# A change to a kernel

A Trainium2 kernel in raw Bass. Each change is traced through the code before it is run; then its result is given, and at the end why.

## The inputs

From the reference program:

~~~python
D_MODEL = 1024
BATCH = 1
SEQ = 1024
DEPTH = 1
PLE_DIM = 256
D_MIX = D_MODEL
GLA_WIDTH = D_MIX // 2
GDN_WIDTH = D_MIX - GLA_WIDTH
GLA_HEADS = 4
GLA_DV = GLA_WIDTH // GLA_HEADS
GLA_DK = GLA_DV // 2
GLA_GATE_RANK = 16
GLA_GATE_NORM = 16.0
GDN_HEADS = 4
GDN_DK = GDN_WIDTH // GDN_HEADS
GDN_DV = GDN_WIDTH // GDN_HEADS
GDN_QKV = 2 * GDN_HEADS * GDN_DK + GDN_HEADS * GDN_DV
CONV_WIDTH = 4
CHUNK = 64
N_EXPERTS = 32
TOP_K = 4
D_FF = D_MODEL
SWIGLU_LIMIT = 7.0
SWIGLU_ALPHA = 1.702
MOE_BLOCK = 128
EPS = 1e-6
IN_SPLITS = (GLA_HEADS * GLA_DK, GLA_HEADS * GLA_DK, GLA_WIDTH, GLA_WIDTH, GLA_GATE_RANK,
             GDN_QKV, GDN_WIDTH, GDN_HEADS, GDN_HEADS)
D_IN = 2 * GLA_HEADS * GLA_DK + 2 * GLA_WIDTH + GLA_GATE_RANK + GDN_QKV + GDN_WIDTH + 2 * GDN_HEADS
kernel_name = 'hybrid_gla_gdn_moe_ple_block'
_drawn_inputs = setup_inputs
def setup_inputs(seed: int = 0) -> dict:
    key = jax.random.key(seed)
    ks = jax.random.split(key, 24)
    f32 = jnp.float32
    def nrm(k, shape, scale):
        return jax.random.normal(k, shape, f32) * scale
    def gain(k, shape):
        return 1.0 + 0.02 * jax.random.normal(k, shape, f32)
    dt = jnp.exp(jax.random.uniform(ks[9], (DEPTH, GDN_HEADS), f32, math.log(1e-3), math.log(1e-1)))
    return {
        'x': nrm(ks[0], (BATCH, SEQ, D_MODEL), 1.0),
        'p': nrm(ks[1], (DEPTH, BATCH, SEQ, PLE_DIM), 1.0),
        'g_mix': gain(ks[2], (DEPTH, D_MODEL)),
        'w_in': nrm(ks[3], (DEPTH, D_MODEL, D_IN), D_MODEL ** -0.5),
        'w_gla_gate': nrm(ks[4], (DEPTH, GLA_GATE_RANK, GLA_HEADS * GLA_DK), GLA_GATE_RANK ** -0.5),
        'b_gla_gate': nrm(ks[5], (DEPTH, GLA_HEADS * GLA_DK), 0.1),
        'g_gla_out': gain(ks[6], (DEPTH, GLA_DV)),
        'w_conv': nrm(ks[7], (DEPTH, CONV_WIDTH, GDN_QKV), CONV_WIDTH ** -0.5),
        'gdn_a_log': jnp.log(jax.random.uniform(ks[8], (DEPTH, GDN_HEADS), f32, 1.0, 16.0)),
        'gdn_dt_bias': dt + jnp.log(-jnp.expm1(-dt)),
        'g_gdn_out': gain(ks[10], (DEPTH, GDN_DV)),
        'w_out': nrm(ks[11], (DEPTH, D_MIX, D_MODEL), D_MIX ** -0.5),
        'g_moe': gain(ks[12], (DEPTH, D_MODEL)),
        'w_router': nrm(ks[13], (DEPTH, D_MODEL, N_EXPERTS), D_MODEL ** -0.5),
        'b_router': nrm(ks[14], (DEPTH, N_EXPERTS), 0.01),
        'w_gate_up': nrm(ks[15], (DEPTH, N_EXPERTS, D_MODEL, 2 * D_FF), D_MODEL ** -0.5),
        'b_gate_up': nrm(ks[16], (DEPTH, N_EXPERTS, 2 * D_FF), 0.01),
        'w_down': nrm(ks[17], (DEPTH, N_EXPERTS, D_FF, D_MODEL), D_FF ** -0.5),
        'b_down': nrm(ks[18], (DEPTH, N_EXPERTS, D_MODEL), 0.01),
        'g_ple_in': gain(ks[19], (DEPTH, D_MODEL)),
        'w_ple_gate': nrm(ks[20], (DEPTH, D_MODEL, D_MODEL), D_MODEL ** -0.5),
        'w_ple_proj': nrm(ks[21], (DEPTH, PLE_DIM, D_MODEL), PLE_DIM ** -0.5),
        'g_ple_post': gain(ks[22], (DEPTH, D_MODEL)),
        'g_final': gain(ks[23], (D_MODEL,)),
    }
def setup_inputs(seed=0):
    import zlib
    import numpy as np
    out = dict(_drawn_inputs(seed))
    spreads = {}
    factors = {'b_gate_up': 8.0,
     'b_down': 8.0,
     'g_ple_in': 21.683,
     'g_ple_post': 21.101,
     'g_final': 8.476}
    for name, (base, spread) in spreads.items():
        noise = np.random.default_rng([zlib.crc32(name.encode()), seed]).standard_normal(out[name].shape)
        drawn = base * np.exp(spread * noise) if base else spread * noise
        out[name] = jnp.asarray(drawn.astype(out[name].dtype))
    for name, factor in factors.items():
        out[name] = (out[name] * factor).astype(out[name].dtype)
    return out
~~~

## The kernel

This version passes the check below. Parts that the changes do not touch are left out, as marked.

~~~python
from contextlib import ExitStack, contextmanager
import numpy as np
import concourse.bass as bass
from concourse import mybir
F32 = mybir.dt.float32
F32R = mybir.dt.float32r
BF16 = mybir.dt.bfloat16
I32 = mybir.dt.int32
U32 = mybir.dt.uint32
ALU = mybir.AluOpType
ACT = mybir.ActivationFunctionType
AX = mybir.AxisListType
P = 128
T, D = 1024, 1024
NT, KT = T // P, D // P
C = 64
NC = T // C
NH = 4
GK = 64
# ... lines 20 to 22 left out
HALF = 512
C_GQK, C_GV, C_GR, C_GLR, C_QKV, C_DZ, C_DAB = 0, 512, 1024, 1536, 1552, 3088, 3600
NQKV = 12
# ... lines 26 to 31 left out
LEVELS = 6
K_ID, K_TRI, K_CHUNK, K_HALF, K_STRICT, K_ONES, K_LEVEL = 0, 128, 256, 384, 640, 768, 896
# ... lines 34 to 65 left out
    def sem(name):
        sems.append(nc.alloc_semaphore(name=f"{stage}_{name}"))
        return sems[-1]
# ... lines 69 to 71 left out
def project(nc, g, sem):
# ... lines 73 to 76 left out
    BANKS, RING_W = 4, 3
# ... lines 78 to 80 left out
    with ExitStack() as ph:
        def sb(name, shape, dt=F32):
            return ph.enter_context(nc.sbuf_tensor(name, shape, dt))
        n_hi, n_lo = sb("n_hi", [P, KT, T], F32R), sb("n_lo", [P, KT, T], F32R)
        w = sb("w_in_pieces", [P, 2, D])
        w_hi, w_lo = sb("w_in_hi", [P, RING_W, D], F32R), sb("w_in_lo", [P, RING_W, D], F32R)
        work = sb("project_work", [P, 6, T + 4])
# ... lines 88 to 90 left out
        ps = ph.enter_context(nc.psum_tensor("project_psum", [P, 8, HALF], F32))
# ... lines 92 to 102 left out
        ident = g.k[:, K_ID:K_ID + P]
# ... lines 104 to 107 left out
        acc = [work[:, 2 + i, 0:T] for i in range(2)]
        sg = work[:, 4, 0:T]
        sq = [work[:, 5, 0:T], work[:, 4, 0:T]]
        rt = [work[:, 2, 0:T], work[:, 3, 0:T]]
        rows = [work[:, i, 0:HALF] for i in range(2)]
# ... lines 113 to 142 left out
        def _(pool):
            for n, u in enumerate(BACK):
                i, h = UNITS[u]
                kind, j = KINDS[i]
                if kind == "gv":
# ... lines 148 to 152 left out
                with nc.allow_non_contiguous_dma(reason="the 128 columns of one head"):
                    pool.dma_start(dst.rearrange("(t p) d -> p t d", p=P)[:, 4 * h:4 * h + 4, j * P:(j + 1) * P],
                                   rows[n % 2].rearrange("p (t c) -> p t c", t=4)).then_inc(rows_out[n % 2], 16)
# ... lines 156 to 158 left out
        def _(pe):
# ... lines 160 to 169 left out
            def unit(u):
                i, h = UNITS[u]
                bank, cols = 2 + u % BANKS, slice(h * HALF, (h + 1) * HALF)
# ... lines 173 to 176 left out
                mm = split_product(pe, ps[:, bank, :], lambda k: w_hi[:, i % RING_W, k * P:(k + 1) * P], lambda k: w_lo[:, i % RING_W, k * P:(k + 1) * P],
                                   lambda k: n_hi[:, k, cols], lambda k: n_lo[:, k, cols], KT)
                mm.then_inc(unit_done, 1)
            def turn_dab():
                pe.wait_ge(emptied, last_unit[4] + 1)
                for t in range(NT):
                    mm = pe.transpose(ps[:, 7, 8 * t:8 * t + 8], g.glrT[32:40, t * P:(t + 1) * P], g.k[32:40, K_ID + 32:K_ID + 40])
# ... lines 184 to 204 left out
            pe.transpose(ps[:, 2, 0:R_END], par_rows[:], g.k[0:R_END, K_ID:K_ID + R_END]).then_inc(par_turned, 1)
# ... lines 206 to 222 left out
        def _(act):
# ... lines 224 to 264 left out
            def keep_back(n):
# ... lines 266 to 268 left out
                if n < 2 * NH:
                    if n >= 2:
                        act.wait_ge(rows_out[n % 2], 16 * (n // 2))
                    act.copy(rows[n % 2], ps[:, 6 + n % 2, :]).then_inc(gv_kept, 1)
# ... lines 273 to 277 left out
            for u, (i, h) in enumerate(UNITS):
# ... lines 279 to 281 left out
                cols = slice(h * HALF, (h + 1) * HALF)
                if kind == "gqk":
                    act.activation(g.gqkT[:, j, cols], src, ACT.Copy,
                                   scale=GK ** -0.5 if j < 2 else 1.0).then_inc(emptied, 1)
                elif kind == "small":
                    act.copy(g.glrT[:, cols], src[0:40, :]).then_inc(emptied, 1)
# ... lines 288 to 321 left out
        def _(dve):
            dve.memset(g.eps[:], EPS).then_inc(g.setup_done, 1)
            def keep_lo(t):
                for q in range(2):
                    ks, cols = slice(4 * q, 4 * q + 4), slice(t * P, (t + 1) * P)
                    dve.wait_ge(n_hi_done, 2 * t + q + 1)
                    dve.tensor_tensor(n_lo[:, ks, cols], ps[:, q, :].rearrange("p (k c) -> p k c", k=4), n_hi[:, ks, cols].bitcast(F32),
                                      ALU.subtract).then_inc(norm_ready, 1)
            def split(i):
                dve.wait_ge(w_hi_done, i + 1)
                dve.tensor_tensor(w_lo[:, i % RING_W], w[:, i % 2], w_hi[:, i % RING_W].bitcast(F32), ALU.subtract).then_inc(w_lo_done, 1)
# ... lines 333 to 355 left out
            for j in range(NQKV):
                for tap in range(TAPS):
                    col = g.par[:, R_CONV + tap * NQKV + j:R_CONV + tap * NQKV + j + 1]
                    seen = raw[j % 2][:, tap:tap + T]
# ... lines 360 to 375 left out
            def gate_product(m):
# ... lines 377 to 379 left out
                dve.tensor_tensor(rows[n % 2], ps[:, 6 + n % 2, :], gsig[n % 2], ALU.mult).then_inc(gate_kept, 1)
# ... lines 381 to 391 left out
def w_in_pieces(w_in):
    small = np.zeros((D, P), np.float32)
    small[:, 0:16], small[:, 32:40] = w_in[0, :, C_GLR:C_GLR + 16], w_in[0, :, C_DAB:C_DAB + 8]
    cols = [w_in[0, :, C_GQK:C_GQK + HALF], small, w_in[0, :, C_QKV:C_QKV + NQKV * P], w_in[0, :, C_GV:C_GV + HALF],
            w_in[0, :, C_GR:C_GR + HALF], w_in[0, :, C_DZ:C_DZ + HALF]]
    return np.ascontiguousarray(np.concatenate(cols, axis=1).reshape(KT, P, -1, P).transpose(2, 1, 0, 3).reshape(-1, P, D))
def gla(nc, g, sem):
    STEPS = [("diag", p) for p in range(2)] + [(l, p) for l in range(LEVELS) for p in range(2)]
    with ExitStack() as ph:
        def sb(name, shape, dt=F32):
# ... lines 402 to 408 stand in the diff
        qe = sb("gla_q_decayed", [P, NH, T])
        kdn = sb("gla_k_decayed", [P, NT, 2 * P])
        S = sb("gla_states", [P, 2, NC, P])
        dec = sb("gla_chunk_decay", [P, 2, NC])
        stat = sb("gla_stat", [P, 2, NT, NH])
        gate = sb("gla_gate_in", [P, 2, HALF])
        on = sb("gla_out_normed", [P, 2, HALF])
        one = sb("gla_one", [P, 1])
# ... lines 417 to 431 stand in the diff
            sp.dma_start(g.gv[:], g.gv_dram.rearrange("(t p) d -> p t d", p=P)).then_inc(gv_in, 16)
            for t in range(NT):
                if t >= 2:
                    sp.wait_ge(normed, NH * (t - 1))
                sp.dma_start(gate[:, t % 2, :], g.gates_dram[0].rearrange("(t p) d -> t p d", p=P)[t]).then_inc(gate_in[t % 2], 16)
        @block.gpsimd
        def _(pool):
# ... lines 439 to 450 stand in the diff
            for p in range(2):
                for h in range(2):
                    pe.matmul(ps[:, 4 + 2 * p + h, :], w_gate[:, p * P:(p + 1) * P], g.glrT[0:16, h * HALF:(h + 1) * HALF],
                              start=True, stop=True).then_inc(pre, 1)
            for n, (level, p) in enumerate(STEPS):
                if n == 1:
                    pe.wait_ge(logs, 2)
                    pe.wait_ge(low, 2)
# ... lines 459 to 478 stand in the diff
                mm.then_inc(k_turned, 1)
            for c in range(NC - 1):
                t, r = c // 2, c % 2
                rows = slice(C * r, C * (r + 1))
                if c == 0:
                    pe.wait_ge(k_natural, 4)
                    pe.wait_ge(gv_in, 16)
                if c >= 4:
                    pe.wait_ge(state_done, 2 * (c - 3))
                for h in range(NH):
                    p, e = h // 2, h % 2
                    mm = pe.matmul(ps[GK * e:GK * (e + 1), c % 4, p * P:(p + 1) * P], kdn[rows, t, p * P + GK * e:p * P + GK * (e + 1)],
                                   g.gv[rows, t, h * P:(h + 1) * P], start=True, stop=True)
# ... lines 492 to 497 left out
                    mm = pe.transpose(ps[:, 6 + t % 2, h * P:(h + 1) * P], on[:, t % 2, h * P:(h + 1) * P], ident)
                mm.then_inc(o_turned, 1)
            for t in range(NT):
                if t >= 1:
                    pe.wait_ge(state_done, 2 * min(2 * t + 1, NC - 1))
                else:
                    pe.wait_ge(state_done, 2)
                    pe.wait_ge(qe_done, 4)
                if t >= 2:
# ... lines 507 to 515 stand in the diff
                if t >= 1:
                    turn_out(t - 1)
            turn_out(NT - 1)
        @block.scalar
        def _(act):
            act.wait_ge(prep, 1)
            for p in range(2):
                act.wait_ge(pre, 2 * p + 2)
                src = ps[:, 4 + 2 * p:6 + 2 * p, :].rearrange("p a c -> p (a c)")
                act.activation(dist[:, p, :], src, ACT.Abs, bias=g.par[:, R_BG + p:R_BG + p + 1]).then_inc(act_pre, 1)
                act.wait_ge(act_pre, 3 * p + 1)
                act.activation(dist[:, p, :], dist[:, p, :], ACT.Exp, scale=-1.0).then_inc(act_pre, 1)
                act.wait_ge(act_pre, 3 * p + 2)
# ... lines 529 to 538 stand in the diff
                act.activation(dist[:, p, :], b[:, p, :], ACT.Exp, scale=1.0 / 16).then_inc(chunk_exp, 1)
            act.activation(dec[:], b[:].rearrange("p a (c i) -> p a c i", i=C)[:, :, :, C - 1], ACT.Exp, scale=1.0 / 16).then_inc(chunk_exp, 1)
            for p in range(2):
                act.wait_ge(last_dist, p + 1)
                act.activation(Q[:, p, :], Q[:, p, :], ACT.Exp, scale=1.0 / 16).then_inc(chunk_exp, 1)
            for t in range(NT):
                act.wait_ge(out_done, t + 1)
                for h in range(NH):
                    act.activation(dist[:, 0, h * P:(h + 1) * P], ps[:, 4 + t % 2, h * P:(h + 1) * P], ACT.Square,
                                   accum_out=stat[:, 0, t, h:h + 1]).then_inc(squares, 1)
                act.wait_ge(squares, NH * (t + 1))
                act.activation(stat[:, 1, t, :], stat[:, 0, t, :], ACT.Sqrt, scale=1.0 / P, bias=g.eps[:, 0:1]).then_inc(roots, 1)
                if t >= 1:
                    act.wait_ge(o_turned, t)
                    act.activation(g.mixA[:, :, (t - 1) * P:t * P], ps[:, 6 + (t - 1) % 2, :].rearrange("p (h c) -> p h c", h=NH),
                                   ACT.Copy, scale=g.par[:, R_GLA:R_GLA + 1]).then_inc(o_kept, 1)
            act.wait_ge(o_turned, NT)
            act.activation(g.mixA[:, :, (NT - 1) * P:T], ps[:, 6 + (NT - 1) % 2, :].rearrange("p (h c) -> p h c", h=NH),
                           ACT.Copy, scale=g.par[:, R_GLA:R_GLA + 1]).then_inc(o_kept, 1)
        @block.vector
        def _(dve):
            reset = K[:, 0, :]
            dve.memset(one[:], 1.0).then_inc(prep, 1)
            dve.memset(reset, 1.0).then_inc(prep, 1)
            dve.wait_ge(prep, 2)
            dve.memset(reset.rearrange("p (c i) -> p c i", i=C)[:, :, 0:1], 0.0).then_inc(prep, 1)
            for p in range(2):
                dve.wait_ge(act_pre, 3 * p + 3)
                src = ps[:, 4 + 2 * p:6 + 2 * p, :].rearrange("p a c -> p (a c)")
                dve.tensor_scalar(Q[:, p, :], src, g.par[:, R_BG + p:R_BG + p + 1], 0.0, ALU.add, ALU.min).then_inc(low, 1)
                dve.wait_ge(low, p + 1)
                dve.tensor_tensor(Q[:, p, :], Q[:, p, :], dist[:, p, :], ALU.subtract).then_inc(logs, 1)
                dve.wait_ge(logs, p + 1)
# ... lines 572 to 613 stand in the diff
                dve.wait_ge(chunk_exp, p + 1)
                for e in range(2):
                    rows = slice(GK * e, GK * (e + 1))
                    dve.tensor_tensor(qe[rows, 2 * p + e, :], g.gqkT[rows, p, :], dist[rows, p, :], ALU.mult).then_inc(qe_done, 1)
                dve.wait_ge(chunk_exp, 4 + p)
                dve.tensor_tensor(K[:, p, :], g.gqkT[:, 2 + p, :], Q[:, p, :], ALU.mult).then_inc(kd_done, 1)
            for q in range(4):
                p, half = q // 2, q % 2
                dve.wait_ge(k_turned, q + 1)
                dve.tensor_copy(kdn[:, 4 * half:4 * half + 4, p * P:(p + 1) * P], ps[:, q, :].rearrange("p (t c) -> p t c", t=4)).then_inc(k_natural, 1)
            for c in range(NC - 1):
# ... lines 625 to 630 left out
            for t in range(NT):
# ... lines 632 to 637 left out
                for h in range(NH):
                    cols = slice(h * P, (h + 1) * P)
                    dve.scalar_tensor_tensor(out=on[:, t % 2, cols], in0=ps[:, 4 + t % 2, cols], scalar=stat[:, 1, t, h:h + 1],
                                             in1=gate[:, t % 2, cols], op0=ALU.mult, op1=ALU.mult).then_inc(normed, 1)
def delta(nc, g, sem):
    with ExitStack() as ph:
        def sb(name, shape, dt=F32):
            return ph.enter_context(nc.sbuf_tensor("dn_" + name, shape, dt))
# ... lines 646 to 654 left out
        S = sb("state", [P, 2, G])
# ... lines 656 to 659 left out
        ps = ph.enter_context(nc.psum_tensor("dn_psum", [P, 8, HALF], F32))
        wT, u = E_, LT
        Y, GN, BETA, BN, EBN, KDS, BKE, SP, AB = range(9)
        ident, tri = g.k[:, K_ID:K_ID + P], g.k[:, K_TRI:K_TRI + P]
        def heads(ap):
            return ap.rearrange("p (h c) -> p h c", h=NH)
        def over(ap):
            return ap.unsqueeze(2).to_broadcast([P, NH, P])
# ... lines 668 to 670 left out
        scaled, rows_done, kq_done, kv_turned = sem("scaled_triangles"), sem("rows"), sem("kk_qk"), sem("kv_turned")
# ... lines 672 to 674 left out
        cut, x_done, x_kept, z_done, z_used, t_done, t_kept = (sem(n) for n in (
            "cut", "x_done", "x_kept", "z_done", "z_used", "inv_turned", "inv_kept"))
# ... lines 677 to 682 left out
        STEPS = [(l, t) for l in range(1, LEVELS) for t in range(NT)]
# ... lines 684 to 695 left out
        def _(pool):
            pool.memset(S[:, 0, :], 0.0).then_inc(s_zero, 1)
            for t in range(NT):
                pool.wait_ge(prod, 3 * t + 1)
                pool.tensor_tensor(heads(aqk[:, t, :]), heads(aqk[:, t, :]), tri.unsqueeze(1).to_broadcast([P, NH, P]), ALU.mult).then_inc(masked, 1)
# ... lines 701 to 703 left out
                pool.tensor_tensor(heads(tmp[:, 5, :]), heads(LT[:, t, :]), g.k[:, K_LEVEL:K_LEVEL + P].unsqueeze(1).to_broadcast([P, NH, P]),
                                   ALU.mult).then_inc(cut0, 1)
                pool.wait_ge(cut0, t + 1)
                pool.tensor_tensor(heads(inv_T[:, t, :]), ident.unsqueeze(1).to_broadcast([P, NH, P]), heads(tmp[:, 5, :]),
                                   ALU.subtract).then_inc(inv0, 1)
            for s, (l, t) in enumerate(STEPS):
# ... lines 710 to 714 left out
                mask = g.k[:, K_LEVEL + l * P:K_LEVEL + (l + 1) * P]
                pool.tensor_tensor(heads(tmp[:, s % 2, :]), heads(LT[:, t, :]), mask.unsqueeze(1).to_broadcast([P, NH, P]), ALU.mult).then_inc(cut, 1)
            for c in range(NC - 1):
# ... lines 718 to 724 left out
        def _(pe):
            def mm4(bank, lhs, rhs, **kw):
                for h in range(NH):
                    mm = pe.matmul(ps[:, bank, h * P:(h + 1) * P], lhs(h), rhs(h), start=True, stop=True)
# ... lines 729 to 734 left out
            for t in range(NT):
                cols = slice(t * P, (t + 1) * P)
# ... lines 737 to 745 left out
                mm4(KK, lambda h: g.qkvT[:, NH + h, cols], lambda h: g.qkvT[:, NH + h, cols]).then_inc(kq_done, 1)
                mm4(QK, lambda h: g.qkvT[:, NH + h, cols], lambda h: g.qkvT[:, h, cols]).then_inc(kq_done, 1)
# ... lines 748 to 750 left out
                for bank, at in ((KN, NH), (VN, 2 * NH)):
                    for h in range(NH):
                        mm = pe.transpose(ps[:, bank, h * P:(h + 1) * P], g.qkvT[:, at + h, cols], ident)
# ... lines 754 to 763 left out
            N = len(STEPS)
            for s in range(N + 2):
                if s < N:
                    l, t = STEPS[s]
                    pe.wait_ge(cut, s + 1)
# ... lines 769 to 775 left out
                if 1 <= s <= N:
                    q = s - 1
                    l, t = STEPS[q]
# ... lines 779 to 782 left out
                if s >= 2 and STEPS[s - 2][0] < LEVELS - 1:
                    q = s - 2
                    l, t = STEPS[q]
# ... lines 786 to 791 left out
            for t in range(NT):
                cols = slice(t * P, (t + 1) * P)
# ... lines 794 to 801 left out
                mm4(6 + t % 2, lambda h: part(inv_T[:, t, :], h), lambda h: g.qkvT[:, 2 * NH + h, cols]).then_inc(sol_done, 1)
# ... lines 803 to 809 left out
            for c in range(NC):
                t, r = c // 2, c % 2
                rows = slice(C * r, C * (r + 1))
                cols = slice(t * P + C * r, t * P + C * (r + 1))
# ... lines 814 to 823 left out
                for h in range(NH):
                    mm = pe.matmul(ps[rows, c % 2, h * P:(h + 1) * P], wT[:, t, h * P + C * r:h * P + C * (r + 1)], part(state, h),
# ... lines 826 to 829 left out
                for h in range(NH):
                    mm = pe.matmul(ps[rows, 4 + t % 2, h * P:(h + 1) * P], g.qkvT[:, h, cols], part(state, h),
                                   start=(h == 0), stop=False, skip_group_check=True)
                pe.wait_ge(delta_done, c + 1)
                if c < NC - 1:
                    if c >= 2:
                        pe.wait_ge(s_done, c - 1)
                    for h in range(NH):
                        mm = pe.matmul(ps[:, 2 + c % 2, h * P:(h + 1) * P], g.qkvT[rows, NH + h, t * P:(t + 1) * P],
                                       tmp[rows, t % 2, h * P:(h + 1) * P], start=True, stop=True)
# ... lines 840 to 842 left out
                if r == 1:
                    pe.wait_ge(masked, NT)
                    for h in range(NH):
                        mm = pe.matmul(ps[:, 4 + t % 2, h * P:(h + 1) * P], part(aqk[:, t, :], h), part(tmp[:, t % 2, :], h),
                                       start=False, stop=(h == NH - 1), skip_group_check=True)
# ... lines 848 to 851 left out
        def _(act):
# ... lines 853 to 855 left out
            act.activation(small[:, AB], small[:, Y], ACT.Abs).then_inc(soft, 1)
            act.wait_ge(soft, 2)
            act.activation(small[:, AB], small[:, AB], ACT.Exp, scale=-1.0).then_inc(soft, 1)
            act.wait_ge(soft, 3)
            act.activation(small[:, AB], small[:, AB], ACT.Ln, bias=one[:, 0:1]).then_inc(soft, 1)
            act.activation(par[:, 0, :], par[:, 0, :], ACT.Exp).then_inc(soft, 1)
            act.wait_ge(small_ready, 2)
            act.activation(small[:, EBN], small[:, BN], ACT.Exp).then_inc(small_exp, 1)
            act.activation(small[:, KDS], small[:, KDS], ACT.Exp).then_inc(small_exp, 1)
            act.activation(decS[:].rearrange("p r t h -> p (r t h)"), ps[:, 7, 64:128], ACT.Exp).then_inc(small_exp, 1)
            for t in range(NT):
# ... lines 867 to 869 left out
                act.activation(tmp[:, 2 + t % 2, :], ps[:, ROWS, :], ACT.Exp).then_inc(row_exp, 1)
                act.wait_ge(apart, NH * (t + 1))
                act.activation(E_[:, t, :], E_[:, t, :], ACT.Exp).then_inc(pair_exp, 1)
# ... lines 873 to 875 left out
                for h in range(NH):
                    act.activation(bk[:, t, h * P:(h + 1) * P], ps[:, KN, h * P:(h + 1) * P], ACT.Copy,
                                   scale=small[:, BKE, t, h:h + 1]).then_inc(nat_done, 1)
                    act.activation(g.qkvT[:, NH + h, t * P:(t + 1) * P], ps[:, KN, h * P:(h + 1) * P], ACT.Copy,
                                   scale=small[:, KDS, t, h:h + 1]).then_inc(nat_done, 1)
                act.wait_ge(kv_turned, 2 * t + 2)
                for h in range(NH):
                    act.activation(g.qkvT[:, 2 * NH + h, t * P:(t + 1) * P], ps[:, VN, h * P:(h + 1) * P], ACT.Copy,
                                   scale=small[:, BETA, t, h:h + 1]).then_inc(v_done, 1)
# ... lines 885 to 887 left out
            N = len(STEPS)
            for s in range(N + 2):
# ... lines 890 to 894 left out
                if s >= 2 and STEPS[s - 2][0] < LEVELS - 1:
                    q = s - 2
                    act.wait_ge(t_done, q + 1)
                    act.copy(inv[:, STEPS[q][1], :], ps[:, 4 + q % 2, :]).then_inc(t_kept, 1)
# ... lines 899 to 901 left out
            def keep_out(t):
                act.wait_ge(o_turned, t + 1)
                act.activation(g.mixB[:, :, t * P:(t + 1) * P], heads(ps[:, 6, :]), ACT.Copy, scale=g.par[:, R_GDN:R_GDN + 1]).then_inc(o_kept, 1)
            for t in range(NT):
# ... lines 906 to 910 left out
                act.activation(stat[:, 1, t, :], stat[:, 0, t, :], ACT.Sqrt, scale=1.0 / P, bias=g.eps[:, 0:1]).then_inc(roots, 1)
# ... lines 912 to 915 left out
        def _(dve):
            dve.memset(one[:], 1.0).then_inc(one_set, 1)
            dve.wait_ge(par_in, 32)
            dve.tensor_tensor(small[:, Y], g.dab[:, :, 0:NH], par[:, 1:2, :].to_broadcast([P, NT, NH]), ALU.add).then_inc(y_ready, 1)
# ... lines 920 to 922 left out
            dve.scalar_tensor_tensor(out=small[:, GN], in0=small[:, SP], scalar=-1.0, in1=par[:, 0:1, :].to_broadcast([P, NT, NH]),
# ... lines 924 to 927 left out
            dve.tensor_tensor(small[:, KDS].rearrange("p t h -> p (t h)"), ps[:, 7, 32:64], small[:, BN].rearrange("p t h -> p (t h)"),
                              ALU.subtract).then_inc(small_ready, 1)
# ... lines 930 to 932 left out
            def scale(t):
# ... lines 934 to 939 left out
            for t in range(NT):
                cols = slice(t * P, (t + 1) * P)
                dve.wait_ge(row_exp, t + 1)
                for h in range(NH):
                    dve.tensor_scalar(E_[:, t, h * P:(h + 1) * P], ps[:, ROWS, h * P:(h + 1) * P], small[:, BN, t, h:h + 1], 0.0,
                                      ALU.subtract, ALU.min).then_inc(apart, 1)
# ... lines 946 to 949 left out
                dve.tensor_tensor(g.qkvT[:, 0:NH, cols], g.qkvT[:, 0:NH, cols], heads(tmp[:, 2 + t % 2, :]), ALU.mult).then_inc(qd_done, 1)
# ... lines 951 to 958 left out
            for s, (l, t) in enumerate(STEPS):
# ... lines 960 to 962 left out
                dve.tensor_tensor(inv_T[:, t, :], inv_T[:, t, :], ps[:, 2 + s % 2, :], ALU.subtract).then_inc(z_used, 1)
# ... lines 964 to 966 left out
            def norm_out(t):
# ... lines 968 to 973 left out
                for h in range(NH):
                    cols = slice(h * P, (h + 1) * P)
                    dve.scalar_tensor_tensor(out=tmp[:, NORM_ON[t % 2], cols], in0=ps[:, 4 + t % 2, cols], scalar=stat[:, 1, t, h:h + 1],
                                             in1=tmp[:, NORM_GATE[t % 2], cols], op0=ALU.mult, op1=ALU.mult).then_inc(normed, 1)
            dve.wait_ge(u_kept, NT)
            dve.wait_ge(s_zero, 1)
            for c in range(NC):
                t, r = c // 2, c % 2
                rows = slice(C * r, C * (r + 1))
# ... lines 983 to 985 left out
                dve.tensor_tensor(tmp[rows, t % 2, :], u[rows, t, :], ps[rows, c % 2, :], ALU.subtract).then_inc(delta_done, 1)
# ... lines 987 to 993 left out
def route(nc, g, sem):
    with ExitStack() as ph:
        def sb(name, shape, dt=F32):
            return ph.enter_context(nc.sbuf_tensor("rt_" + name, shape, dt))
# ... lines 998 to 1004 left out
        rows = xnT[:, 0:6]
# ... lines 1006 to 1012 left out
        ps = ph.enter_context(nc.psum_tensor("rt_psum", [P, 8, HALF], F32))
# ... lines 1014 to 1019 left out
        turned, kept, logits, logit_sb, top_done, index_done, index_f, hot_done, chosen_done = (sem(n) for n in (
# ... lines 1021 to 1026 left out
        def _(sp):
# ... lines 1028 to 1034 left out
            sp.dma_start(rows[:, 0:4], g.b_gate_up.rearrange("a e (j c) -> (a e j) c", c=P).rearrange("(q r) c -> r q c", r=P)).then_inc(rows_in, 16)
            sp.dma_start(rows[:, 4:6], g.b_down.rearrange("a e (j c) -> (a e j) c", c=P).rearrange("(q r) c -> r q c", r=P)).then_inc(rows_in, 16)
# ... lines 1037 to 1050 left out
        def _(pe):
# ... lines 1052 to 1067 left out
            def turn_tile(t):
                pe.wait_ge(normed, t + 1)
                if t >= 1:
                    pe.wait_ge(kept, 2 * t)
# ... lines 1072 to 1075 left out
            def router_tile(t):
                pe.wait_ge(kept, 2 * (t + 1))
# ... lines 1078 to 1109 left out
        def _(act):
            def keep_turned(t):
                for q in range(2):
# ... lines 1113 to 1115 left out
                    act.copy(xnT[:, 4 * q:4 * q + 4, :], ps[:, 4 + q, :].rearrange("p (k c) -> p k c", k=4)).then_inc(kept, 1)
            for t in range(NT):
# ... lines 1118 to 1123 left out
                act.activation(stat[:, 1, t:t + 1], stat[:, 0, t:t + 1], ACT.Sqrt, scale=1.0 / D, bias=g.eps[:, 0:1]).then_inc(rooted, 1)
                keep_turned(t)
            for t in range(NT):
                act.wait_ge(neg_done, t + 1)
                act.activation(top[:, t, 0:TOPK], top[:, t, 0:TOPK], ACT.Exp, bias=neg[:, t, 0:1], accum_out=neg[:, t, 1:2]).then_inc(exp_done, 1)
# ... lines 1129 to 1188 left out
class Experts:
    GATE_UP = [(0, 1), (2, 3)]
    DOWN = (4, 5)
    TURN, LIST = 6, 7
    def __init__(self, nc, g, sem, ph):
        self.nc, self.g = nc, g
        def sb(name, shape, dt=F32):
            return ph.enter_context(nc.sbuf_tensor("ex_" + name, shape, dt))
# ... lines 1197 to 1199 left out
        self.step = sb("step", [P, 2, NT, E])
# ... lines 1201 to 1221 left out
        self.ps = ph.enter_context(nc.psum_tensor("ex_psum", [P, 8, HALF], F32))
# ... lines 1223 to 1245 left out
    def dve_find(self, dve, x, e):
        dve.wait_ge(self.list_summed, x)
        dve.tensor_tensor(self.mark[:], self.g.k[:, K_IOTA:K_IOTA + CAP].unsqueeze(1).to_broadcast([P, NT, CAP]),
                          self.g.place[:, :, bass.ds(e, 1)].to_broadcast([P, NT, CAP]), ALU.is_equal).then_inc(self.marked, 1)
# ... lines 1250 to 1252 left out
        for rows, index, n in ((self.rows_a[:], self.list_a, 0), (self.rows_b[0:CAP - P, :], self.list_b, 1)):
# ... lines 1254 to 1270 left out
    def dve_order(self, dve):
        g, step = self.g, self.order_step
# ... lines 1273 to 1281 left out
        dve.memset(self.key[:, 0:1], float(2 * T * E)).then_inc(step, 1)
# ... lines 1283 to 1318 left out
    def dve_slots(self, dve):
# ... lines 1320 to 1335 left out
        dve.tensor_tensor(g.share[:], g.top[:, :, 0:TOPK], g.neg[:, :, 1:2].to_broadcast([P, NT, TOPK]), ALU.mult).then_inc(self.share_done, 1)
# ... lines 1337 to 1361 left out
        for half, bank in ((0, gate_bank), (1, up_bank)):
# ... lines 1363 to 1389 left out
    def act_sigmoid(self, act, m, c):
        act.wait_ge(self.gu_kept, 16 * m + 4 * c + 2 + 8)
        act.wait_ge(self.act_step, 8 * m + 2 * c + 2)
        act.activation(self.sig[:, c % 2], self.gate[:, c % 2], ACT.Sigmoid, scale=1.702).then_inc(self.sig_done, 1)
    def pe_down(self, pe, m, c, width):
        w = ring_slot(self.g, 8 + c).rearrange("p (k n) -> p k n", k=KT)
        bank = self.DOWN[c % 2]
# ... lines 1397 to 1411 left out
    def pe_turn_y(self, pe, fill, kept, q):
        if q == 0:
            pe.wait_ge(self.yT_kept, kept)
# ... lines 1415 to 1433 left out
def experts(nc, g, sem):
    with ExitStack() as ph:
        x = Experts(nc, g, sem, ph)
        block = ph.enter_context(nc.Block())
        def rows(region):
# ... lines 1439 to 1463 left out
        def _(sp):
# ... lines 1465 to 1498 left out
            def fill(r):
                into = g.y_dram[Y_FIRST:, :].rearrange("(r n p) d -> r p n d", r=ROUNDS - 1, p=P)[bass.ds(r - 1, 1)]
                sp.dma_start(into.rearrange("a p n d -> (a p) n d"),
                             x.y_a[:].unsqueeze(1).to_broadcast([P, Y_ROUND // P, D])).then_inc(x.filled, 16)
# ... lines 1503 to 1623 left out
def finish(nc, g, sem):
    AHEAD = 2
    with ExitStack() as ph:
        def sb(name, shape, dt=F32):
            return ph.enter_context(nc.sbuf_tensor("fi_" + name, shape, dt))
        w_gate, w_proj, post, final = g.ple_weights
        w_hi, w_lo = sb("w_gate_hi", [P, KT, D], F32R), sb("w_gate_lo", [P, KT, D], F32R)
        y = [sb("rows", [P, TOPK, D]), g.ring_a[:, 0:2].rearrange("p s (k n) -> p (s k) n", n=D)]
# ... lines 1632 to 1638 left out
        ps = ph.enter_context(nc.psum_tensor("fi_psum", [P, 8, HALF], F32))
# ... lines 1640 to 1677 left out
        def _(pe):
# ... lines 1679 to 1693 left out
            def gate(t):
# ... lines 1695 to 1700 left out
                for half in range(2):
                    if half == 1 and t + 1 < NT:
                        turn(t + 1)
                    cols = slice(half * HALF, (half + 1) * HALF)
# ... lines 1705 to 1723 left out
        def _(act):
            def embed(t):
# ... lines 1726 to 1728 left out
                act.activation(stat[:, 1, t:t + 1], stat[:, 0, t:t + 1], ACT.Sqrt, scale=1.0 / D, bias=g.eps[:, 0:1]).then_inc(pe_root, 1)
# ... lines 1730 to 1842 left out
def program(nc, arrays, out):
# ... lines 1844 to 1859 left out
    with ExitStack() as ctx:
        def sb(name, shape, dt=F32):
            return ctx.enter_context(nc.sbuf_tensor(name, shape, dt))
# ... lines 1863 to 1868 left out
        with ExitStack() as mixed:
            with ExitStack() as mixers:
                g.dab = mixers.enter_context(nc.sbuf_tensor("dab", [P, NT, 8], F32))
                g.qkvT = mixers.enter_context(nc.sbuf_tensor("qkvT", [P, NQKV, T], F32))
                with ExitStack() as gl:
                    g.gqkT = gl.enter_context(nc.sbuf_tensor("gqkT", [P, 4, T], F32))
# ... lines 1875 to 1877 left out
                    g.gv = gl.enter_context(nc.sbuf_tensor("gv", [P, NT, HALF], F32))
# ... lines 1879 to 1923 left out
~~~

## The check

Each version is built for the chip and then run in the instruction-level simulator with its race detector on. The run must end, and the outputs must be finite and agree with the reference within bounds. A version can fail by a data race, a semaphore race, a deadlock, NaN or inf, wrong values, a read of memory that it has not written, or a refusal by the build. The simulator fills memory that was never written with NaN and refuses most reads of bytes that still belong to an earlier tile. The race detector takes semaphore waits and drains, with what follows from them, as order. Queue order serves between TensorE's matmuls and transposes, except in the row-tile case below; on another engine it does not order a compute instruction's write after an earlier compute instruction's read, whatever the distance. It also counts as data races, when nothing orders them, two engines on one PSUM bank and 32-partition quadrant, reads included; two matmuls from different row tiles of one tiling mode into one bank and quadrant; and two Pool instructions in which different Q7 cores both read or both write the same 16 partitions, the cores being counted from each operand's start partition. A wait on an engine's compute instruction covers its earlier compute instructions. Most reads of SBUF or PSUM bytes last written under another tensor's name are refused, padding included.

## Change 1, to the kernel above

~~~diff
--- before.py
+++ after.py
@@ -402,7 +402,8 @@
             return ph.enter_context(nc.sbuf_tensor(name, shape, dt))
         w_gate = sb("w_gla_gate", [16, 2 * P])
         b = sb("gla_b", [P, 2, T])
-        A = sb("gla_scores", [P, NH, NT, P])
+        A = sb("gla_scores", [P, NH, NT, C])
+        cut = sb("gla_level_masks", [P, 1 + LEVELS, C])
         dist = sb("gla_dist", [P, 2, T])
         Q = sb("gla_q_level", [P, 2, T])
         K = sb("gla_k_level", [P, 2, T])
@@ -417,15 +418,23 @@
         ps = ph.enter_context(nc.psum_tensor("gla_psum", [P, 8, HALF], F32))
         wg_in, gv_in, gate_in = sem("w_gate_in"), sem("gv_in"), [sem(f"gate_in{i}") for i in range(2)]
         prep, pre, act_pre, low, logs, run_sum = sem("prepared"), sem("gate_product"), sem("act_softplus"), sem("low"), sem("logs"), sem("running_sum")
-        zeroed, dist_done, decay_done, q_done, k_done = sem("zeroed"), sem("distance"), sem("level_decay"), sem("q_level"), sem("k_level")
+        zeroed, decay_done, q_done, k_done = sem("zeroed"), sem("level_decay"), sem("q_level"), sem("k_level")
+        masks_done, q_dist, k_dist = sem("level_masks"), sem("q_distance"), sem("k_distance")
         score_done, kept = sem("scores"), sem("scores_kept")
         edge_exp, chunk_exp, qe_done, last_dist, kd_done = sem("edge_exp"), sem("chunk_exp"), sem("q_decayed"), sem("last_dist"), sem("k_decayed")
         k_turned, k_natural, added, state_done = sem("k_turned"), sem("k_natural"), sem("state_added"), sem("state_done")
         out_done, squares, roots, inverses, normed, o_turned, o_kept = (sem(n) for n in ("out", "out_squares", "out_roots", "out_inverse", "out_normed", "out_turned", "out_kept"))
         ident = g.k[:, K_ID:K_ID + P]
         block = ph.enter_context(nc.Block())
-        def bank_of(step, half, parity):
-            return 4 * (step % 2) + 2 * half + parity
+        def bank_of(step, parity):
+            return 2 * (step % 4) + parity
+        def halves(ap, level):
+            m = 1 << level
+            v = ap.rearrange("p (a i) -> p a i", i=2 * m)
+            return v[:, :, 0:m], v[:, :, m:2 * m]
+        def middle(level, p):
+            m = 1 << level
+            return b[:, p, :].rearrange("p (a i) -> p a i", i=2 * m)[:, :, m - 1:m].to_broadcast([P, T // (2 * m), m])
         @block.sync
         def _(sp):
             sp.dma_start(w_gate[:], g.w_gla_gate.rearrange("a k n -> (a k) n")).then_inc(wg_in, 16)
@@ -439,12 +448,27 @@
             pool.memset(A[:], 0.0).then_inc(zeroed, 1)
             pool.memset(qe[:], 0.0).then_inc(zeroed, 1)
             pool.memset(S[:, :, 0, :], 0.0).then_inc(zeroed, 1)
+            pool.wait_ge(run_sum, 2)
+            pool.memset(K[:], 0.0).then_inc(zeroed, 1)
+            def k_distance(n):
+                level, p = STEPS[n]
+                if n >= 4:
+                    pool.wait_ge(q_done, n - 3)
+                    pool.wait_ge(k_done, n - 3)
+                pool.tensor_tensor(halves(dist[:, n % 2, :], level)[0], middle(level, p), halves(b[:, p, :], level)[0], ALU.subtract).then_inc(k_dist, 1)
+            k_distance(2)
+            k_distance(3)
             for n in range(2, len(STEPS)):
                 level, p = STEPS[n]
                 pool.wait_ge(decay_done, n - 1)
                 if n >= 4:
-                    pool.wait_ge(score_done, 4 * (n - 1))
-                pool.tensor_tensor(K[:, n % 2, :], g.gqkT[:, 2 + p, :], dist[:, n % 2, :], ALU.mult).then_inc(k_done, 1)
+                    pool.wait_ge(score_done, 2 * (n - 1))
+                else:
+                    pool.wait_ge(zeroed, 5)
+                pool.tensor_tensor(halves(K[:, n % 2, :], level)[0], halves(g.gqkT[:, 2 + p, :], level)[0], halves(dist[:, n % 2, :], level)[0],
+                                   ALU.mult).then_inc(k_done, 1)
+                if n + 2 < len(STEPS):
+                    k_distance(n + 2)
         @block.tensor
         def _(pe):
             pe.wait_ge(wg_in, 16)
@@ -459,20 +483,20 @@
                 if n >= 2:
                     pe.wait_ge(q_done, n - 1)
                     pe.wait_ge(k_done, n - 1)
-                    pe.wait_ge(kept, 4 * (n - 1))
-                for half in range(2):
-                    for parity in range(2):
-                        rows = slice(GK * parity, GK * (parity + 1))
-                        for i in range(4):
-                            t = 4 * half + i
-                            cols = slice(t * P, (t + 1) * P)
-                            kk, qq = (g.gqkT[rows, 2 + p, cols], g.gqkT[rows, p, cols]) if level == "diag" else (K[rows, n % 2, cols], Q[rows, n % 2, cols])
-                            mm = pe.matmul(ps[:, bank_of(n, half, parity), i * P:(i + 1) * P], kk, qq, start=True, stop=True)
-                        mm.then_inc(score_done, 1)
+                if n >= 4:
+                    pe.wait_ge(kept, 2 * (n - 3))
+                for parity in range(2):
+                    rows = slice(GK * parity, GK * (parity + 1))
+                    for c in range(NC):
+                        t, r = c // 2, c % 2
+                        cols = slice(c * C, (c + 1) * C)
+                        kk, qq = (g.gqkT[rows, 2 + p, cols], g.gqkT[rows, p, cols]) if level == "diag" else (K[rows, n % 2, cols], Q[rows, n % 2, cols])
+                        mm = pe.matmul(ps[C * r:C * (r + 1), bank_of(n, parity), t * C:(t + 1) * C], kk, qq, start=True, stop=True)
+                    mm.then_inc(score_done, 1)
             for q in range(4):
                 p, half = q // 2, q % 2
                 pe.wait_ge(kd_done, p + 1)
-                pe.wait_ge(kept, 4 * len(STEPS))
+                pe.wait_ge(kept, 2 * len(STEPS))
                 for i in range(4):
                     t = 4 * half + i
                     mm = pe.transpose(ps[:, q, i * P:(i + 1) * P], K[:, p, t * P:(t + 1) * P], ident)
@@ -507,9 +531,10 @@
                     pe.wait_ge(normed, NH * (t - 1))
                 bank = 4 + t % 2
                 for h in range(NH):
-                    pe.matmul(ps[:, bank, h * P:(h + 1) * P], A[:, h, t, :], g.gv[:, t, h * P:(h + 1) * P],
-                              start=(h == 0), stop=False, skip_group_check=True)
                     for r in range(2):
+                        rows = slice(C * r, C * (r + 1))
+                        pe.matmul(ps[rows, bank, h * P:(h + 1) * P], A[rows, h, t, :], g.gv[rows, t, h * P:(h + 1) * P],
+                                  start=(h == 0), stop=False, skip_group_check=True)
                         mm = pe.matmul(ps[C * r:C * (r + 1), bank, h * P:(h + 1) * P], qe[:, h, t * P + C * r:t * P + C * (r + 1)],
                                        S[:, h // 2, 2 * t + r, :], start=False, stop=(h == NH - 1), skip_group_check=True)
                 mm.then_inc(out_done, 1)
@@ -529,10 +554,9 @@
                 act.activation(dist[:, p, :], dist[:, p, :], ACT.Ln, bias=one[:, 0:1]).then_inc(act_pre, 1)
                 act.wait_ge(act_pre, 3 * p + 3)
             for n in range(2, len(STEPS)):
-                act.wait_ge(dist_done, n - 1)
-                act.activation(dist[:, n % 2, :], dist[:, n % 2, :], ACT.Abs).then_inc(edge_exp, 1)
-                act.wait_ge(edge_exp, n - 1)
-                act.activation(dist[:, n % 2, :], dist[:, n % 2, :], ACT.Exp, scale=-1.0 / 16).then_inc(decay_done, 1)
+                act.wait_ge(q_dist, n - 1)
+                act.wait_ge(k_dist, n - 1)
+                act.activation(dist[:, n % 2, :], dist[:, n % 2, :], ACT.Exp, scale=1.0 / 16).then_inc(decay_done, 1)
             act.wait_ge(q_done, len(STEPS) - 2)
             act.wait_ge(k_done, len(STEPS) - 2)
             for p in range(2):
@@ -572,42 +596,44 @@
                 dve.wait_ge(prep, 3)
                 dve.tensor_tensor_scan(b[:, p, :], reset, Q[:, p, :], 0.0, ALU.mult, ALU.add).then_inc(run_sum, 1)
             dve.wait_ge(run_sum, 2)
-            dve.wait_ge(zeroed, 3)
-            def distance(n):
+            def q_distance(n):
                 level, p = STEPS[n]
-                m = 1 << level
-                v = b[:, p, :].rearrange("p (a i) -> p a i", i=2 * m)
                 if n >= 4:
                     dve.wait_ge(q_done, n - 3)
                     dve.wait_ge(k_done, n - 3)
-                dve.tensor_tensor(dist[:, n % 2, :].rearrange("p (a i) -> p a i", i=2 * m), v,
-                                  v[:, :, m - 1:m].to_broadcast([P, T // (2 * m), 2 * m]), ALU.subtract).then_inc(dist_done, 1)
+                dve.tensor_tensor(halves(dist[:, n % 2, :], level)[1], halves(b[:, p, :], level)[1], middle(level, p), ALU.subtract).then_inc(q_dist, 1)
             def q_level(n):
                 level, p = STEPS[n]
                 dve.wait_ge(decay_done, n - 1)
                 if n >= 4:
-                    dve.wait_ge(score_done, 4 * (n - 1))
-                dve.tensor_tensor(Q[:, n % 2, :], g.gqkT[:, p, :], dist[:, n % 2, :], ALU.mult).then_inc(q_done, 1)
+                    dve.wait_ge(score_done, 2 * (n - 1))
+                dve.tensor_tensor(halves(Q[:, n % 2, :], level)[1], halves(g.gqkT[:, p, :], level)[1], halves(dist[:, n % 2, :], level)[1],
+                                  ALU.mult).then_inc(q_done, 1)
             def keep(n):
                 level, p = STEPS[n]
-                mask = g.k[:, K_ID:K_ID + P] if level == "diag" else g.k[:, K_LEVEL + level * P:K_LEVEL + (level + 1) * P]
-                for half in range(2):
-                    for parity in range(2):
-                        dve.wait_ge(score_done, 4 * n + 2 * half + parity + 1)
-                        dve.copy_predicated(A[:, 2 * p + parity, 4 * half:4 * half + 4, :],
-                                            mask.bitcast(I32).unsqueeze(1).to_broadcast([P, 4, P]),
-                                            ps[:, bank_of(n, half, parity), :].rearrange("p (t c) -> p t c", t=4)).then_inc(kept, 1)
-            distance(2)
-            distance(3)
+                mask = cut[:, 0 if level == "diag" else 1 + level, :]
+                for parity in range(2):
+                    dve.wait_ge(score_done, 2 * n + parity + 1)
+                    dve.copy_predicated(A[:, 2 * p + parity], mask.bitcast(I32).unsqueeze(1).to_broadcast([P, NT, C]),
+                                        ps[:, bank_of(n, parity), :].rearrange("p (t c) -> p t c", t=NT)).then_inc(kept, 1)
+            q_distance(2)
+            q_distance(3)
+            for r in range(2):
+                rows, cols = slice(C * r, C * (r + 1)), slice(C * r, C * (r + 1))
+                dve.tensor_copy(cut[rows, 0, :], g.k[rows, K_ID:K_ID + P][:, cols]).then_inc(masks_done, 1)
+                dve.tensor_copy(cut[rows, 1:, :], g.k[rows, K_LEVEL:K_LEVEL + LEVELS * P].rearrange("p (l c) -> p l c", c=P)[:, :, cols]).then_inc(masks_done, 1)
+            dve.memset(Q[:], 0.0).then_inc(zeroed, 1)
+            dve.wait_ge(masks_done, 4)
+            dve.wait_ge(zeroed, 5)
             for n in range(len(STEPS)):
                 keep(n)
                 if n + 2 < len(STEPS):
                     q_level(n + 2)
                 if n + 4 < len(STEPS):
-                    distance(n + 4)
+                    q_distance(n + 4)
             for p in range(2):
                 v = b[:, p, :].rearrange("p (a i) -> p a i", i=C)
-                dve.wait_ge(score_done, 4 * len(STEPS))
+                dve.wait_ge(score_done, 2 * len(STEPS))
                 dve.tensor_tensor(Q[:, p, :].rearrange("p (a i) -> p a i", i=C), v[:, :, C - 1:C].to_broadcast([P, NC, C]), v,
                                   ALU.subtract).then_inc(last_dist, 1)
             for p in range(2):
~~~

### Trace

1. Hunks in order.
 - Buffers: `A` goes from [P, NH, NT, 128] to [P, NH, NT, 64], and `cut` [P, 7, 64] is new.
 - Semaphores: `dist_done` goes; `masks_done`, `q_dist`, `k_dist` come. `bank_of(step, parity)` is `2 * (step % 4) + parity`. `halves` and `middle` are new.
 - Pool: memset of `K` after `run_sum`, `k_distance`, half-width `K` products.
 - PE scores: 16 chunk matmuls of 64 keys by 64 queries per parity, with thresholds in units of 2. The transposes' wait on `kept` changes.
 - PE output: the `A` matmul is split per chunk.
 - ACT: no Abs, one Exp with scale 1/16, waits on `q_dist` and `k_dist`.
 - DVE: `q_distance`, half-width `q_level`, one `copy_predicated` per parity, mask copies, memset of `Q`.

2. Space. `A` drops from 16384 to 8192 bytes per partition and `cut` adds 7*64*4 = 1792. The total shrinks.

3. Values. `STEPS` has 14 entries; n = 2 + 2*level + p, so n % 2 = p. `b` is a running sum of non-positive logs, restarted every 64 columns, so it falls inside a chunk. The lower half gets `middle - b` and the upper half `b - middle`, both at most 0. Exp with scale 1/16 equals the old exp(-|b - middle|/16). The largest block is 2*32 = 64, so no block crosses a restart.

4. Do the unwritten halves of `K` and `Q` hurt? `K[:, p]` at level l+1 writes positions 0..2m-1 of each 4m block; the rest keeps level l's values or zeros. PE reads the whole row, and all of it is finite because of `pool.memset(K[:], 0.0)` and `dve.memset(Q[:], 0.0)`. Such products land outside key-lower, query-upper positions, and the level mask must select only those for the old midpoint factorisation to hold. `copy_predicated` drops the others.

5. Masks. `cut[rows, 0, :]` takes the identity's diagonal 64-block, and `cut[rows, 1:, :]` takes six level blocks with rows and columns of the same r. All 7*64 columns on both partition halves are written before `dve.wait_ge(masks_done, 4)`, against 2+2 increments. Destination, mask and source are all [P, 8, 64], and the bitcast of 1.0 is nonzero.

6. `zeroed`. Pool adds 4 (A, qe, S, K) and DVE adds 1 (Q). Both printed waits ask for 5, the full total, so no subset can satisfy them. `K[:, 0]` served as `reset` for the scan; Pool's `wait_ge(run_sum, 2)` precedes its memset. DVE's memset of `Q` follows its own `run_sum` wait, which covers the scans' reads. The removed `zeroed, 3` wait is replaced by 5 before `keep(0)`.

7. `dist`. First use: Pool and DVE write slots 0 and 1 for n = 2, 3. The earlier readers are DVE's subtractions with `logs`, which `run_sum` 2 covers; ACT's Ln lies behind them through `act_pre`. The two engines write complementary halves, so bytes are disjoint, and their union is the full row that ACT reads. At n = 4 both wait for `q_done` 1 and `k_done` 1, the products of n = 2. At n = 13 both wait for 10, the products of n = 11. ACT waits for n-1 on both counters, and the products wait for `decay_done` n-1. The slot is closed on each side.

8. `Q`/`K` reuse. At n = 4 both wait `score_done` 6, which is steps 0..2 complete. At n = 13 the wait is 24, steps 0..11. For n = 2, 3 only the memsets precede, ordered by `zeroed` 5 on both engines.

9. Score banks. Steps 0,1,2,3 use (0,1),(2,3),(4,5),(6,7). Step 4 waits `kept` 2, step 0 evacuated; step 13 waits 20, steps 0..9 evacuated, and its banks were step 9's. Banks 4 to 7 held the gate product, read by ACT and DVE; the waits at n == 1 on `logs` 2 and `low` 2 precede step 2. Parity fixes the bank, so one bank sees one row tile per step; the r halves use different quadrants. Columns `t * C` end at 512.

10. The old wait on `kept` also ordered `keep(n)` after `keep(n-2)`, which write the same part of `A`. Is that order lost? `keep(n)` waits for step n's scores, which waited `q_done` n-1, that is `q_level(n)`. That instruction sits after `keep(n-2)` on DVE, and a wait on it covers earlier ones. For n = 2: `keep(0)`, `q_level(2)`, score 2, `keep(2)`. For n = 13: `keep(11)`, `q_level(13)`, score 13. The order survives.

11. Deadlock. Pool: `k_distance(2)`, `(3)`, `K(2)` needing `zeroed` 5 and `decay_done` 1, then `k_distance(4)` needing `q_done` 1. DVE: distances, masks, memset, `keep(0)`, `q_level(2)`, `q_distance(4)` needing `k_done` 1. `K(2)` needs nothing from DVE beyond the memset and `q_distance(2)`, so neither is circular. In the middle, `q_level(8)` needs scores of step 6, which need `q_done` 5, `k_done` 5 and `kept` 6, all issued earlier. `kept` ends at 28, as the transposes ask.

12. Output matmuls. `A[rows, h, t, :]` is 64 keys by 64 queries and `g.gv[rows, t, ...]` has the same start partition; output goes to `ps[rows]`. For r = 0, h = 0 `start` clears quadrants 0 and 1; `qe` then adds; h = 1 finds its columns clear and overwrites. r = 1 clears only quadrants 2 and 3. The Trainium skill's PSUM page gives the zero region as bank times written quadrants, so r = 1 does not disturb r = 0. The cross-chunk part of `A` was always zero, so nothing is lost.

13. Row tiles there. Quadrants 0-1 see `A` only from rows 0-63 and quadrants 2-3 only from rows 64-127. The `qe` matmul spans all 128 rows, another tiling mode, over an overlapping part of the array. The stated conflict is between different row tiles of one mode, which does not occur. The mixture of a 64-row and a 128-row matmul accumulating in one place remains the least certain point.

14. Tail. `Q` is rewritten after `score_done` 28 and `K` after `chunk_exp` 4+p, behind it. ACT's reuse of `dist` waits `q_done` 12 and `k_done` 12, the exact totals. Pool operands are all SBUF and start at partition 0, so its cores keep their partitions. Level 0 gives [P, 512, 1] operands, equal in shape.

15. Weighing. No fault was found. The riskiest new access is the 64-row `A` matmul accumulated with the full-row `qe` matmul; `ps[rows, bank, ...]` with `A[rows, h, t, :]` keeps each quadrant to one 64-row tile. Next is the shared `dist` row, closed by ACT's paired `q_dist` and `k_dist` waits. The forecast is a pass.

Verdict before the run: it passes the check (chance of passing: 84 in 100).

### Result

The version passed the check. It also gave the right result on a Trainium2 chip.

## Why change 1 passed

A near version failed with a data race:

~~~text
RaceCondition: Single-core race (core 0)
WRITE(gla_k_level) without proper synchronization with prior op WRITE(gla_k_level) which is DVE instruction #167, but this WRITE is only synchronized with DVE instructions through #165.
Prior Instruction I-3895 : DVE Memset out=[dt.float32@gla_k_level_set:[[2048, 128], [1, 1024]]] mode=Const constant=1065353216  update:S[gla_prepared]++1
Current Instruction I-2912 :  PL Memset out=[dt.float32@gla_k_level_set:[[2048, 128], [1, 2048]]] mode=Const constant=0  update:S[gla_zeroed]++1
~~~

From that version to this one:

~~~diff
--- before.py
+++ after.py
@@ -449,4 +449,5 @@
             pool.memset(qe[:], 0.0).then_inc(zeroed, 1)
             pool.memset(S[:, :, 0, :], 0.0).then_inc(zeroed, 1)
+            pool.wait_ge(run_sum, 2)
             pool.memset(K[:], 0.0).then_inc(zeroed, 1)
             def k_distance(n):
~~~

The place most easily broken is the added `pool.memset(K[:], 0.0)`. `K[:, 0, :]` is also `reset`: DVE fills it with 1.0, zeroes the first column of each chunk, and both `tensor_tensor_scan` calls read it as the restart factor. Pool and DVE are independent queues, so only a semaphore can put the zero fill after those uses. `pool.wait_ge(run_sum, 2)` does so: each scan adds 1, so 2 means that both scans are complete, and they lie behind the `reset` memsets.

The near version differs by that one line. Its message names the pair: the DVE memset of 1024 elements with constant 1065353216, the bits of 1.0, updating `gla_prepared`, and Pool's memset of 2048 elements updating `gla_zeroed`. Pool was synchronised with DVE only through #165, while the write is #167. The deciding rule is the checker's: queue order on one engine gives no order with another. The architecture page of the Trainium skill says the same of the chip's engines. An early zero could also reach the scans' reads and spoil `b`; that outcome is not run.

The refilled rows stay ordered afterwards: `zeroed` totals 4 from Pool and 1 from DVE, so a wait for 5 needs every memset.

The trace in hindsight. The forecast was right. Step 6 decided it: it saw that `K[:, 0]` served as `reset` and closed the fill with `wait_ge(run_sum, 2)`. Step 4 has one false detail: "the rest keeps level l's values or zeros". At level l+1, positions 3m to 3m + m/2 - 1 of a 4m block can still hold level l-1's values, since level l rewrote only 2m to 3m-1 there. They are finite too, so its conclusion stands. The other numbers recount correctly, among them 28 for `kept` and 12 for `q_done`. Steps 4 and 12 rest on mask contents that the printed code does not build. The open doubt in step 13, a 64-row matmul accumulating with a full-row one, is settled for this kernel by the simulator and, separately, by the chip run.

To carry over. When a change adds a clearing memset on another engine, look for every alias of the buffer, here `reset` for `K[:, 0, :]`, and check that a semaphore wait covers the last read and write through it.
